# A change to a kernel

A Trainium2 kernel in Tile for eight cores. Each change is traced through the code before it is run; then its result is given, and at the end why.

## The inputs

From the reference program:

~~~python
D_MODEL = 1024
BATCH = 1
SEQ = 2048
DEPTH = 1
GRID_W = 64
CTX_LEN = 256
ROPE_THETA = 10000.0
Q_BLOCK = 128
EPS = 1e-6
MLA_HEADS = 6
MLA_NOPE = 64
MLA_ROPE = 32
MLA_V = 64
MLA_Q_RANK = 256
MLA_KV_RANK = 128
GQA_HEADS = 6
GQA_KV_HEADS = 2
GQA_HEAD_DIM = 64
CONV_WIDTH = 256
D_FF = 4 * D_MODEL
MLA_OUT = MLA_HEADS * MLA_V
GQA_OUT = GQA_HEADS * GQA_HEAD_DIM
MIX_WIDTH = MLA_OUT + GQA_OUT + CONV_WIDTH
GQA_KV_W = GQA_KV_HEADS * GQA_HEAD_DIM
KV_COLS = MLA_KV_RANK + MLA_ROPE + 2 * GQA_KV_W
Q_COLS = MLA_Q_RANK + GQA_HEADS * GQA_HEAD_DIM
IN_COLS = KV_COLS + Q_COLS + 3 * CONV_WIDTH
ALPHA = (2.0 * DEPTH) ** 0.25
BETA = (8.0 * DEPTH) ** -0.25
N_MOD = 6
kernel_name = "hybrid_mla_gqa_shortconv_dit_trunk"
_drawn_inputs = setup_float32
def setup_float32(seed: int = 0) -> dict:
    key = jax.random.key(0)
    ks = jax.random.split(key, 24)
    nrm = jax.random.normal
    f32 = jnp.float32
    d = D_MODEL
    return {
        "x": nrm(ks[0], (BATCH, SEQ, d), f32),
        "c": nrm(ks[1], (BATCH, d), f32),
        "ctx": nrm(ks[2], (BATCH, CTX_LEN, d), f32),
        "c_ctx": nrm(ks[3], (d,), f32),
        "w_ada": nrm(ks[4], (DEPTH, d, N_MOD * d), f32) * (0.5 * d ** -0.5),
        "b_ada": nrm(ks[5], (DEPTH, N_MOD * d), f32) * 0.01,
        "w_in": nrm(ks[6], (DEPTH, d, IN_COLS), f32) * d ** -0.5,
        "g_cq": 1.0 + 0.1 * nrm(ks[7], (DEPTH, MLA_Q_RANK), f32),
        "w_uq": nrm(ks[8], (DEPTH, MLA_Q_RANK, MLA_HEADS * (MLA_NOPE + MLA_ROPE)), f32) * MLA_Q_RANK ** -0.5,
        "g_ckv": 1.0 + 0.1 * nrm(ks[9], (DEPTH, MLA_KV_RANK), f32),
        "w_ukv": nrm(ks[10], (DEPTH, MLA_KV_RANK, MLA_HEADS * (MLA_NOPE + MLA_V)), f32) * MLA_KV_RANK ** -0.5,
        "g_qn": 1.0 + 0.1 * nrm(ks[11], (DEPTH, GQA_HEAD_DIM), f32),
        "g_kn": 1.0 + 0.1 * nrm(ks[12], (DEPTH, GQA_HEAD_DIM), f32),
        "w_conv": nrm(ks[13], (DEPTH, 3, CONV_WIDTH), f32) * 3.0 ** -0.5,
        "w_o": nrm(ks[14], (DEPTH, MIX_WIDTH, d), f32) * (BETA * MIX_WIDTH ** -0.5),
        "ln1_g": 1.0 + 0.1 * nrm(ks[15], (DEPTH, d), f32),
        "ln1_b": 0.02 * nrm(ks[16], (DEPTH, d), f32),
        "w_mlp1": nrm(ks[17], (DEPTH, d, D_FF), f32) * d ** -0.5,
        "w_mlp2": nrm(ks[18], (DEPTH, D_FF, d), f32) * (BETA * D_FF ** -0.5),
        "ln2_g": 1.0 + 0.1 * nrm(ks[19], (DEPTH, d), f32),
        "ln2_b": 0.02 * nrm(ks[20], (DEPTH, d), f32),
    }
def setup_float32(seed=0):
    import zlib
    import numpy as np
    out = dict(_drawn_inputs(seed))
    spreads = {}
    factors = {'ctx': 8.0,
     'c_ctx': 8.0,
     'b_ada': 6.302,
     'g_cq': 8.0,
     'w_uq': 7.373,
     'g_ckv': 8.0,
     'g_qn': 8.0,
     'g_kn': 8.0,
     'ln1_b': 2.875,
     'ln2_b': 2.957}
    for name, (base, spread) in spreads.items():
        noise = np.random.default_rng([zlib.crc32(name.encode()), seed]).standard_normal(out[name].shape)
        drawn = base * np.exp(spread * noise) if base else spread * noise
        out[name] = __import__('jax').numpy.asarray(drawn.astype(out[name].dtype))
    for name, factor in factors.items():
        out[name] = (out[name] * factor).astype(out[name].dtype)
    return out
def setup_inputs():
    return {k: jnp.asarray(v).astype(jnp.bfloat16) for k, v in setup_float32(0).items()}
~~~

## The kernel

This version passes the check below. Parts that the changes do not touch are left out, as marked.

~~~python
import numpy as np
import concourse.bass as bass
import concourse.tile as tile
from concourse import mybir
BF = mybir.dt.bfloat16
FH = mybir.dt.float16
F32 = mybir.dt.float32
ACT = mybir.ActivationFunctionType
ALU = mybir.AluOpType
AX = mybir.AxisListType
ALPHA = 2.0 ** 0.25
EPS = 1e-6
# ... lines 13 to 40 left out
def kernel(tc: tile.TileContext, ins: dict, outs: list) -> None:
# ... lines 42 to 53 left out
    with ExitStack() as es:
        cp = es.enter_context(tc.sbuf_pool(name="const", bufs=1))
        big = es.enter_context(tc.sbuf_pool(name="big", bufs=1))
        wk = es.enter_context(tc.sbuf_pool(name="wk", bufs=2))
        ps = es.enter_context(tc.psum_pool(name="ps", bufs=1))
        def S1(shape, dt=F32, name="s1"):
            return ps.tile(shape, dt, tag="s1", bufs=2, name=name)
        def S2(shape, dt=F32, name="s2"):
            return ps.tile(shape, dt, tag="s2", bufs=3, name=name)
        def PV(shape, dt=F32, name="pv"):
            return ps.tile(shape, dt, tag="pv", bufs=1, name=name)
# ... lines 65 to 71 left out
        VCMr = big.tile([32, 8, 390], FH, tag="VCMr", name="VCMr")
# ... lines 73 to 75 left out
        ccr = cp.tile([128, 2], BF, name="ccr")
        wada = big.tile([128, 6144], BF, tag="wada", name="wada")
        cstt = cp.tile([128, 2, 128], FH, name="cstt")
        ident = cstt[:, 0, :]
        swp = cstt[:, 1, :]
        xin = big.tile([128, 2, 1024], BF, tag="xin", name="xin")
        zin = big.tile([32, 1024], BF, tag="KTs", name="zin")
        winA = big.tile([128, 8, 1056], BF, tag="A1", name="winA")
        winB = big.tile([128, 8, 768], BF, tag="A2", name="winB")
        winv = ins["w_in"][0].rearrange("(j p) c -> p j c", p=128)
        prA = cp.tile([48, 128], BF, name="prA")
        prC = cp.tile([5, 128], BF, name="prC")
        prB = cp.tile([22, 128], BF, name="prB")
        rg = cp.tile([128, 2, 256], FH, name="rg")
        rm = cp.tile([96, 2, 256], FH, name="rm")
        wukv = cp.tile([128, 768], BF, name="wukv")
        wuq = cp.tile([128, 2, 576], BF, name="wuq")
# ... lines 93 to 98 left out
        nc.sync.dma_start(xin[:], ins["x"][0].rearrange("(t p) d -> p t d", p=128))
# ... lines 100 to 106 left out
        warm = cp.tile([128, 512], BF, name="warm")
        nc.vector.memset(warm[:], 1.0)
        epsc = cp.tile([128, 2], F32, name="epsc")
        nc.vector.memset(epsc[:, 0:1], EPS)
        nc.vector.memset(epsc[:, 1:2], EPS / ALPHA ** 2)
# ... lines 112 to 122 left out
        def send(k, dst, src, pat):
            return CC.remote_dma_broadcast_einops(dst, src, remote_sem=CC.sems[k], repeat=pat)
        def heat(n):
            w = PV([128, 512], name="wm")
            for _ in range(n):
                nc.tensor.matmul(w[:], lhsT=warm[:, 0:128], rhs=warm[:], start=True, stop=True)
        sc = cp.tile([128, 2], F32, name="sc")
        nc.scalar.activation(sc[:], ccr[:], ACT.Exp, scale=-1.0)
        nc.vector.tensor_scalar(sc[:], sc[:], 1.0, None, op0=ALU.add)
        nc.vector.reciprocal(sc[:], sc[:])
        sh = cp.tile([128, 2], FH, name="sh")
        nc.vector.tensor_tensor(sh[:], sc[:], ccr[:], op=ALU.mult)
        heat(5)
        adp = PV([128, 16, 2], name="adp")
        for t in range(16):
            nc.tensor.matmul(adp[:, t, :], lhsT=wada[:, t * 128:(t + 1) * 128], rhs=sh[:], start=True, stop=True)
        heat(3)
# ... lines 140 to 154 left out
        identb = cp.tile([128, 128], BF, name="identb")
        nc.vector.tensor_copy(identb[:], ident)
        PAD16 = 33632256.0
        KTs = big.tile([96, 6, 288], FH, tag="KTs2", name="KTs")
        KGs = big.tile([64, 2, 288], FH, tag="KGs", name="KGs")
        VGs = big.tile([128, 2, 2, 65], FH, tag="VGs", name="VGs")
        VMs = big.tile([128, 2, 6, 65], FH, tag="VMs", name="VMs")
        VCGs = big.tile([32, 2, 65], FH, tag="VCGs", name="VCGs")
        VCMs = big.tile([32, 6, 65], FH, tag="VCMs", name="VCMs")
        QT = big.tile([128, 6, 256], FH, tag="QT", name="QT")
        QG = big.tile([128, 6, 256], FH, tag="QG", name="QG")
        AM = [cp.tile([128, 2, 128], FH, name=f"AM{i}") for i in range(2)]
# ... lines 167 to 171 left out
        nc.vector.memset(QT[96:128], 0.0)
        for i in range(2):
            nc.vector.memset(AM[i][:], 0.0)
        def pad(e, K, r0):
            e.memset(K[r0:128].rearrange("p h c -> p (h c)").bitcast(F32), PAD16)
# ... lines 177 to 180 left out
        for q in range(2):
            tp = S1([128, 4, 256], BF, name="tp")
            tps.append(tp)
            for jj in range(4):
                j = q * 4 + jj
                for t in range(2):
                    nc.tensor.transpose(tp[:, jj, t * 128:(t + 1) * 128], xin[:, t, j * 128:(j + 1) * 128], identb[:])
        tpc = S2([128, 8, 32], BF, name="tpc")
        for j in range(8):
            nc.tensor.transpose(tpc[:, j, :], zin[:, j * 128:(j + 1) * 128], identb[0:32, 0:32])
        pps = PV([128, 64], BF, name="pps")
        nc.tensor.transpose(pps[:, 0:48], prA[:], identb[0:48, 0:48])
# ... lines 193 to 195 left out
        nc.vector.tensor_scalar(pT[:, 8:16], pT[:, 8:16], 1.0, None, op0=ALU.add)
        heat(7)
        ppc = PV([128, 64], BF, name="ppc")
        nc.tensor.transpose(ppc[:, 0:5], prC[:], identb[0:5, 0:5])
# ... lines 200 to 202 left out
        nc.vector.tensor_reduce(Mx[:].rearrange("p t c -> p (t c)"), M1[:].rearrange("p r f -> p f r"), AX.X, ALU.add)
        nc.vector.tensor_tensor(Mx[:], Mx[:], bT[:, 0:16].unsqueeze(2).to_broadcast([128, 16, 2]), op=ALU.add)
        uT = big.tile([128, 8, 288], FH, tag="uT", name="uT")
        ct = wk.tile([128, 8, 32], F32, tag="t1", name="ct")
        JO = [0, 4, 1, 5, 2, 6, 3, 7]
        for j in JO:
            tp = tps[j // 4]
            jj = j % 4
            if j < 4:
                nc.vector.tensor_scalar(uT[:, j, 0:256], tp[:, jj, :], Mx[:, 8 + j, 0:1], Mx[:, j, 0:1], op0=ALU.mult, op1=ALU.add)
            else:
                nc.scalar.activation(uT[:, j, 0:256], tp[:, jj, :], ACT.Identity, scale=Mx[:, 8 + j, 0:1], bias=Mx[:, j, 0:1])
            if j == 0:
                nc.vector.tensor_tensor(ct[:], tpc[:], Mx[:, 8:16, 1:2].to_broadcast([128, 8, 32]), op=ALU.mult)
                nc.vector.tensor_tensor(uT[:, :, 256:288], ct[:], Mx[:, 0:8, 1:2].to_broadcast([128, 8, 32]), op=ALU.add)
        def proj(ps_ap, c0, n, rows=288):
            for k, j in enumerate(JO):
                l = winA[:, j, c0:c0 + n] if c0 < 1056 else winB[:, j, c0 - 1056:c0 - 1056 + n]
                nc.tensor.matmul(ps_ap, lhsT=l, rhs=uT[:, j, 0:rows], start=(k == 0), stop=(k == 7))
        def square(pp, rows):
            sq = wk.tile([128, rows], F32, tag="sq", bufs=3, name="sq")
            nc.scalar.activation(sq[:], pp, ACT.Square)
            return sq
        def stat(sqs, onesm, rows, mk):
            st = mk([128, rows], name="st")
            for i, sq in enumerate(sqs):
                nc.tensor.matmul(st[:], lhsT=onesm, rhs=sq[:], start=(i == 0), stop=(i == len(sqs) - 1))
            return st
        def rstd(st, n, rows):
            r = wk.tile([128, rows], F32, tag="rstd", bufs=3, name="rstd")
            nc.scalar.activation(r[:], st[:], ACT.Ln, scale=1.0 / n, bias=epsc[:, 0:1])
            nc.scalar.activation(r[:], r[:], ACT.Exp, scale=-0.5)
            return r
        nc.vector.tensor_copy(pC[:], ppc[:, 0:5])
        nc.vector.tensor_scalar(gqs[:, 0:1], pC[:, 2:3], 0.125, None, op0=ALU.mult)
        nc.vector.tensor_scalar(gqs[:, 1:3], pC[:, 3:5], float(96 ** -0.5), None, op0=ALU.mult)
        gk = S2([128, 288], name="gk")
        proj(gk[:], 160, 128)
        sqg = square(gk[:], 288)
        vg = S1([128, 3, 128], name="vg")
        def vgt(t):
            nn = 128 if t < 2 else 32
            for j in range(8):
                nc.tensor.matmul(vg[0:nn, t, :], lhsT=uT[:, j, t * 128:t * 128 + nn], rhs=winA[:, j, 288:416], start=(j == 0), stop=(j == 7))
        def sendK(k, K, Ks):
            n1 = send(k, K[:, :, 0:2048].rearrange("p h (r c) -> p h r c", r=8), Ks[:, :, 0:256], "R p h f -> S p h R f")
            n2 = send(k, K[:, :, 2048:2304].rearrange("p h (r c) -> p h r c", r=8), Ks[:, :, 256:288], "R p h f -> S p h R f")
            CC.wait_inc(CC.sems[k], n1 + n2, acquire=[K])
        def sendV(k, V, Vs, VCr, VCs):
            n1 = send(k, V[:].rearrange("p r t c -> p r (t c)"), Vs[:].rearrange("p t h c -> p (t h c)"), "R p f -> S p R f")
            n2 = send(k, VCr[:], VCs[:].rearrange("p h c -> p (h c)"), "R p f -> S p R f")
            CC.wait_inc(CC.sems[k], n1 + n2, acquire=[V[:], VCr[:]])
        VCG = big.tile([128, 2, 130], FH, tag="VCG", name="VCG")
        VCM = big.tile([128, 2, 390], FH, tag="VCM", name="VCM")
        gqA = S1([128, 2, 512], name="gqA")
# ... lines 258 to 260 left out
        def gq_proj(jj):
            if jj == 2:
                gqp[2] = S2([128, 256], name="gq2")[:]
            proj(gqp[jj], 672 + jj * 128, 128, rows=256)
            sqq.append(square(gqp[jj], 256))
        gqn = [None] * 3
        rq_ = [None] * 3
        def gq_fin(jj, st):
            rq_[jj] = rstd(st, 64, 256)
        def gq_nrm(jj):
            gqn[jj] = wk.tile([128, 256], FH, tag="gqn", bufs=2, name="gqn")
            nc.vector.scalar_tensor_tensor(gqn[jj][:], gqp[jj], gqs[:, 0:1], rq_[jj][:], op0=ALU.mult, op1=ALU.mult)
        def gq_rope(jj):
            rq = S2([128, 256], name="rq")
            nc.tensor.matmul(rq[:], lhsT=swp, rhs=gqn[jj][:], start=True, stop=True)
            t1 = wk.tile([128, 256], F32, tag="t1", name="t1")
            t2 = wk.tile([128, 256], F32, tag="t2", name="t2")
            nc.gpsimd.tensor_tensor(t1[:], gqn[jj][:], rg[:, 0, :], op=ALU.mult)
            nc.vector.tensor_tensor(t2[:], rq[:], rg[:, 1, :], op=ALU.mult)
            for i in range(2):
                q = slice(i * 64, i * 64 + 64)
                nc.vector.tensor_tensor(QG[0:64, jj * 2 + i, :], t1[q], t2[q], op=ALU.add)
        gq_proj(0)
        stg = stat([sqg], bonesf[:], 288, PV)
        r_g = rstd(stg, 64, 288)
        gkn = wk.tile([128, 288], FH, tag="gkn", bufs=1, name="gkn")
        nc.vector.scalar_tensor_tensor(gkn[:], gk[:], pC[:, 1:2], r_g[:], op0=ALU.mult, op1=ALU.mult)
        vgt(0)
        st0 = stat([sqq[0]], bonesf[:], 256, S2)
        rot = PV([128, 256], name="rot")
        nc.tensor.matmul(rot[:], lhsT=swp, rhs=gkn[:, 0:256], start=True, stop=True)
        t1 = wk.tile([128, 256], F32, tag="t1", name="t1")
        t2 = wk.tile([128, 256], F32, tag="t2", name="t2")
        nc.vector.tensor_tensor(t1[:], gkn[:, 0:256], rg[:, 0, :], op=ALU.mult)
        for h in range(2):
            nc.scalar.copy(KGs[0:64, h, 256:288], gkn[h * 64:h * 64 + 64, 256:288])
        gq_fin(0, st0)
        gq_proj(1)
        nc.vector.tensor_tensor(t2[:], rot[:], rg[:, 1, :], op=ALU.mult)
        for h in range(2):
            q = slice(h * 64, h * 64 + 64)
            nc.vector.tensor_tensor(KGs[0:64, h, 0:256], t1[q], t2[q], op=ALU.add)
# ... lines 303 to 308 left out
        st1 = stat([sqq[1]], bonesf[:], 256, PV)
        nc.scalar.copy(VCGs[:, :, 0:64], vg[0:32, 2, :].rearrange("p (h c) -> p h c", h=2))
        gq_fin(1, st1)
        nc.scalar.copy(VGs[:, :, :, 0:64], vg[:, 0:2, :].rearrange("p t (h c) -> p t h c", h=2))
# ... lines 313 to 323 left out
        st2 = stat([sqq[2]], bonesf[:], 256, PV)
        gq_fin(2, st2)
        ck = S2([128, 288], name="ck")
        proj(ck[:], 0, 128)
        sqc = square(ck[:], 288)
        ckn = big.tile([128, 288], FH, tag="ckn", name="ckn")
        kps = wk.tile([96, 288], FH, tag="kps", bufs=1, name="kps")
        kpr = wk.tile([96, 288], FH, tag="kpr", bufs=1, name="kpr")
        wuv = wukv[:].rearrange("p (h c) -> p h c", c=128)[:, :, 64:128]
        cqn = big.tile([128, 2, 256], FH, tag="cqn", name="cqn")
        X = {}
        def m_stat():
            stc = stat([sqc], onesf[:], 288, PV)
            X["rc"] = rstd(stc, 128, 288)
        def m_kp():
            kp = S2([128, 288], name="kp")
            proj(kp[64:96, :], 128, 32)
            nc.scalar.copy(kps[64:96], kp[64:96, :])
        def m_ckn():
            nc.vector.scalar_tensor_tensor(ckn[:], ck[:], pC[:, 0:1], X["rc"][:], op0=ALU.mult, op1=ALU.mult)
        def m_kpr():
            rot2 = PV([128, 256], name="rot2")
            nc.tensor.matmul(rot2[64:96, :], lhsT=swp[64:96, 64:96], rhs=kps[64:96, 0:256], start=True, stop=True)
            u1 = wk.tile([96, 256], F32, tag="t1", name="u1")
            u2 = wk.tile([96, 256], F32, tag="t2", name="u2")
            nc.gpsimd.tensor_tensor(u1[64:96], kps[64:96, 0:256], rm[64:96, 0, :], op=ALU.mult)
            nc.vector.tensor_tensor(u2[64:96], rot2[64:96, :], rm[64:96, 1, :], op=ALU.mult)
            nc.vector.tensor_tensor(kpr[64:96, 0:256], u1[64:96], u2[64:96], op=ALU.add)
            nc.scalar.copy(kpr[64:96, 256:288], kps[64:96, 256:288])
        def m_kn(h):
            kn = S2([128, 288], name="kn")
            nc.tensor.matmul(kn[0:64, :], lhsT=wukv[:, h * 128:h * 128 + 64], rhs=ckn[:], start=True, stop=True)
            nc.scalar.copy(KTs[0:64, h, :], kn[0:64, :])
        def m_pe(i):
            nc.scalar.copy(KTs[64:96, 3 * i:3 * i + 3, :], kpr[64:96, :].unsqueeze(1).to_broadcast([32, 3, 288]))
            sendK(3 + 2 * i, KT2[i][0:96], KTs[:, 3 * i:3 * i + 3, :])
        def m_vp(t):
            nn = 128 if t < 2 else 32
            vp = S2([128, 6, 64], name="vp")
            nc.tensor.matmul(vp[0:nn], lhsT=ckn[:, t * 128:t * 128 + nn], rhs=wuv, start=True, stop=True)
            nc.scalar.copy(VMs[:, t, :, 0:64] if t < 2 else VCMs[:, :, 0:64], vp[0:nn])
# ... lines 365 to 368 left out
        def q_cq(i):
            cqp[i] = S2([128, 256], name="cq")[:]
            proj(cqp[i], 416 + i * 128, 128, rows=256)
            X["sq%d" % i] = square(cqp[i], 256)
        def q_stat():
            stq = stat([X["sq0"], X["sq1"]], onesf[:], 256, PV)
            X["rq"] = rstd(stq, 256, 256)
        def q_cqn():
            for i in range(2):
                nc.vector.scalar_tensor_tensor(cqn[:, i, :], cqp[i], gqs[:, 1 + i:2 + i], X["rq"][:], op0=ALU.mult, op1=ALU.mult)
        mixT = big.tile([128, 8, 256], FH, tag="mixT", name="mixT")
        prx = big.tile([128, 2, 258], FH, name="prx")
        pr = prx[:, :, 1:257]
        cbs = big.tile([128, 2, 256], FH, name="cbs")
        chs = [None, None]
        def conv_a(j):
            a = S2([128, 256], name="cva")
            proj(a[:], 1056 + j * 128, 128, rows=256)
            chs[j] = wk.tile([128, 256], F32, tag="sq", bufs=3, name="chs")
            nc.scalar.copy(chs[j][:], a[:])
        def conv_b(j):
            a = S2([128, 256], name="cvc")
            proj(a[:], 1568 + j * 128, 128, rows=256)
            nc.vector.tensor_tensor(pr[:, j, :], a[:], chs[j][:], op=ALU.mult)
        def conv_c(j):
            b = S2([128, 256], name="cvb")
            proj(b[:], 1312 + j * 128, 128, rows=256)
            nc.scalar.copy(cbs[:, j, :], b[:])
# ... lines 397 to 403 left out
        def ada2(q):
            if q == 0:
                ad2["p"] = S2([128, 32], name="adp2")
# ... lines 407 to 409 left out
            if q == 1:
                nc.scalar.copy(ad2["s"][:], ad2["p"][:])
                n = send(6, M2[:], ad2["s"][:], "R p f -> S p R f")
                CC.wait_inc(CC.sems[6], n, acquire=[M2[:]])
        def mq(h):
            qp = S2([128, 256], name="qp")
            for i in range(2):
                nc.tensor.matmul(qp[0:96, :], lhsT=wuq[:, i, h * 96:(h + 1) * 96], rhs=cqn[:, i, :], start=(i == 0), stop=(i == 1))
            nc.scalar.copy(QT[0:96, h, :], qp[0:96, :])
        def mq_rope(h):
            rq = S2([128, 256], name="rqm")
            nc.tensor.matmul(rq[64:96, :], lhsT=swp[64:96, 64:96], rhs=QT[64:96, h, :], start=True, stop=True)
            t1 = wk.tile([96, 256], F32, tag="t1", name="t1")
            t2 = wk.tile([96, 256], F32, tag="t2", name="t2")
            nc.gpsimd.tensor_tensor(t1[64:96], QT[64:96, h, :], rm[64:96, 0, :], op=ALU.mult)
            nc.vector.tensor_tensor(t2[64:96], rq[64:96, :], rm[64:96, 1, :], op=ALU.mult)
            nc.gpsimd.tensor_tensor(QT[64:96, h, :], t1[64:96], t2[64:96], op=ALU.add)
        W = {}
        def load(nm, tag, shape, src):
            W[nm] = big.tile(shape, BF, tag=tag, name=nm)
            nc.sync.dma_start(W[nm][:], src)
        pB = cp.tile([128, 22], F32, name="pB")
        def params2():
            pps2 = S2([128, 64], BF, name="pps2")
            nc.tensor.transpose(pps2[:, 0:22], prB[:], identb[0:22, 0:22])
            nc.scalar.copy(pB[:], pps2[:, 0:22])
        Mv = cp.tile([128, 32], F32, name="Mv")
        uA = cp.tile([128, 8], F32, name="uA")
        uB = cp.tile([128, 8], F32, name="uB")
        Mvh = cp.tile([128, 32], FH, name="Mvh")
        def mods():
            nc.vector.tensor_reduce(Mv[:], M2[:].rearrange("p r f -> p f r"), AX.X, ALU.add)
            nc.vector.tensor_tensor(Mv[:], Mv[:], pT[:, 16:48], op=ALU.add)
            nc.vector.tensor_copy(Mvh[:], Mv[:])
            t14 = cp.tile([128, 8], F32, name="t14")
            nc.vector.tensor_scalar(t14[:], Mv[:, 16:24], 1.0, None, op0=ALU.add)
            nc.vector.tensor_tensor(uA[:], t14[:], pB[:, 6:14], op=ALU.mult)
            nc.vector.tensor_tensor(uB[:], t14[:], pB[:, 14:22], op=ALU.mult)
            nc.vector.tensor_tensor(uB[:], uB[:], Mv[:, 8:16], op=ALU.add)
        rows = {}
        def bcrow(ci, nm, half, sc_):
            if half == 0:
                rows[nm] = big.tile([128, 1024], FH, tag=nm, name=nm)
            p = S2([128, 512], name="bcp")
            for j in range(4):
                jj = ci * 8 + half * 4 + j
                nc.tensor.matmul(p[:, j * 128:(j + 1) * 128], lhsT=Mvh[:, jj:jj + 1].to_broadcast([128, 128]), rhs=ident, start=True, stop=True)
            nc.scalar.activation(rows[nm][:, half * 512:(half + 1) * 512], p[:], ACT.Copy, scale=sc_)
        def conv_pool():
            nc.gpsimd.tensor_copy(prx[:, :, 0], HB[:, bass.ds(pidv, 1), 2:4].rearrange("p o c -> p (o c)"))
            nc.gpsimd.tensor_copy(prx[:, :, 257], HB[:, bass.ds(pidv + 2, 1), 0:2].rearrange("p o c -> p (o c)"))
            for j in range(2):
                acc = wk.tile([128, 256], F32, tag="t1", name="acc")
                tmp = wk.tile([128, 256], F32, tag="t2", name="tmp")
                nc.gpsimd.tensor_scalar(acc[:], prx[:, j, 0:256], pB[:, j:j + 1], None, op0=ALU.mult)
                for w in range(1, 3):
                    nc.gpsimd.tensor_scalar(tmp[:], prx[:, j, w:w + 256], pB[:, 2 * w + j:2 * w + j + 1], None, op0=ALU.mult)
                    nc.gpsimd.tensor_tensor(acc[:], acc[:], tmp[:], op=ALU.add)
                nc.gpsimd.tensor_tensor(mixT[:, 6 + j, :], acc[:], cbs[:, j, :], op=ALU.mult)
        def fold(eng, w, a, row):
            eng.tensor_tensor(w[:, a, :].bitcast(FH), w[:, a, :], rows[row][:], op=ALU.mult)
        def load_early():
            load("wo", "A2", [128, 8, 1024], ins["w_o"][0].rearrange("(j p) c -> p j c", p=128))
        def load_ln():
            W["lnr"] = big.tile([128, 4, 1024], BF, tag="VCMr", name="lnr")
            for i, nm in enumerate(["ln1_g", "ln1_b", "ln2_g", "ln2_b"]):
                nc.sync.dma_start(W["lnr"][:, i, :], ins[nm][0].partition_broadcast(128))
            for i in range(2):
                nc.gpsimd.tensor_scalar(W["lnr"][:, i, :].bitcast(FH), W["lnr"][:, i, :], ALPHA, None, op0=ALU.mult)
        T = {}
        def at(step, f, *args):
            T.setdefault(step, []).append((f, args))
        at(0, mq, 4)
        at(1, mq, 5)
        for h in range(6):
            at(2 + 3 * h, mq_rope, h)
        at(0, load, "w1q0", "A1", [128, 8, 1024], w1v[:, :, 0:1024])
        at(3, conv_a, 1)
        at(5, conv_b, 1)
        at(7, conv_c, 1)
        at(9, halo)
        at(10, load_early)
        at(11, params2)
        at(19, ada2, 0)
        at(21, ada2, 1)
        at(22, ccs.close)
        at(22, load, "w2x", "wada", [128, 6, 1024], w2v[:, 0:6, :])
        at(23, conv_pool)
        at(38, mods)
        for half in range(2):
            at(39 + 2 * half, bcrow, 0, "m2", half, 1.0 / ALPHA)
            at(43 + 2 * half, bcrow, 3, "m5", half, 1.0)
        for j in range(8):
            at(47, lambda j=j: fold(nc.gpsimd, W["wo"], j, "m2"))
        for j in range(6):
            at(48, lambda j=j: fold(nc.gpsimd, W["w2x"], j, "m5"))
        at(56, load, "w2k", "KG", [128, 4, 1024], w2v[:, 6:10, :])
        at(57, load_ln)
        for j in range(4):
            at(58, lambda j=j: fold(nc.gpsimd, W["w2k"], j, "m5"))
        at(85, load, "w1q1", "B1", [128, 8, 1024], w1v[:, :, 1024:2048])
        O = big.tile([128, 2, 768], FH, tag="uT", name="O")
        order = list(range(6, 12)) + list(range(6))
        def hd(h):
            if h >= 6:
                g = h - 6
                return QG, g, KG, g // 3, 64, VG, VCG, g // 3
            return QT, h, KT2[h // 3], h % 3, 96, VM, VCM, h
        mxs = {}
        dq = []
        def p1_chunk(n):
            idx, c6 = divmod(n, 6)
            if idx >= 12:
                return
            Q, qi, K, ki, kd, _, _, _ = hd(order[idx])
            t, c = divmod(c6, 3)
            if c6 == 0:
                mxs[idx] = wk.tile([128, 2, 3], F32, tag="mx", bufs=3, name="mx")
            mx = mxs[idx]
            s = S1([128, 1024], name="s")
            l = Q[:, qi, t * 128:(t + 1) * 128]
# ... lines 531 to 537 stand in the diff
                nc.vector.tensor_scalar(A[:, :, kd], nm[:], 0.0625, None, op0=ALU.mult)
                nc.vector.scalar_tensor_tensor(A[:, :, kd + 1], nm[:], 0.0625, A[:, :, kd], op0=ALU.mult, op1=ALU.subtract)
            elif dq:
                dq.pop(0)()
        def p1_fin(idx):
            if idx >= 12:
                return
            Q, qi, K, ki, kd, _, _, _ = hd(order[idx])
            A = AM[0 if kd == 64 else 1]
            mt = S2([128, 2, 128], name="mt")
# ... lines 548 to 554 stand in the diff
            h = order[idx]
            _, _, _, _, _, V, VC, vi = hd(h)
            if g == 0:
                pvs[idx] = PV([128, 2, 65], name="pv")
            pv = pvs[idx]
            P = Ps[idx]
            for e in range(2):
                kt = 2 * g + e
                v = V[:, kt // 2, kt % 2, vi * 65:vi * 65 + 65] if kt < 16 else VC[:, kt - 16, vi * 65:vi * 65 + 65]
                for t in range(2):
                    nc.tensor.matmul(pv[:, t, :], lhsT=P[:, kt, t * 128:(t + 1) * 128], rhs=v, start=(kt == 0 and t == 0), stop=(kt == 17), skip_group_check=True)
            if g == 8:
                pe = wk.tile([128, 2, 65], F32, tag="pe", name="pe")
                nc.scalar.copy(pe[:], pv[:])
                rc = wk.tile([128, 2], F32, tag="rc", name="rc")
                dq.append(lambda: nc.vector.reciprocal(rc[:], pe[:, :, 64]))
                def onorm():
                    for t in range(2):
                        nc.vector.tensor_scalar(O[:, t, h * 64:h * 64 + 64], pe[:, t, 0:64], rc[:, t:t + 1], None, op0=ALU.mult)
                dq.append(onorm)
        def tail_pair(j):
            tp = S2([128, 256], FH, name="tpo")
# ... lines 577 to 582 stand in the diff
                1: [lambda: gq_rope(2), lambda: q_cq(0)],
                2: [m_ckn, m_kpr, lambda: q_cq(1)],
                3: [lambda: m_kn(0), q_stat, lambda: m_kn(1)],
                4: [lambda: m_kn(2), lambda: m_pe(0), q_cqn, lambda: m_vp(0), lambda: m_vp(1)],
                5: [lambda: m_vp(2), m_v, lambda: conv_a(0)],
                6: [lambda: m_kn(3), lambda: m_kn(4), lambda: m_kn(5), lambda: m_pe(1)],
                7: [lambda: p1_fin(0), lambda: conv_b(0), lambda: mq(0), lambda: mq(1)],
                8: [lambda: conv_c(0), lambda: mq(2), lambda: mq(3)],
            }
            for n in range(LEAD):
                p1_chunk(n)
                for f in PRO.get(n, ()):
# ... lines 595 to 605 stand in the diff
                        Ps[idx] = big.tile([128, 18, 256], FH, tag="P", bufs=2, name="P")
                    s = S2([128, 2, 256], name="sT")
                    for e in range(2):
# ... lines 609 to 715 stand in the diff
                load("w2c", "B1", [128, 6, 1024], w2v[:, 26:32, :])
                w2m += [(W["w2c"], a) for a in range(6)]
            if f >= 11:
                fold(nc.vector, *w2m[f - 1], "m5")
        fold(nc.vector, *w2m[31], "m5")
        OUTs = big.tile([128, 2, 1024], BF, tag="mixT", name="OUTs")
        OUTr = [big.tile([128, 8, 1024], BF, tag=g, name="OUTr") for g in ("C", "B2")]
        zf = big.tile([128, 1024], FH, tag="xin", name="zf")
        for t in range(2):
            y = S1([128, 1024], name="y2")
            st = wk.tile([128, 2, 6], F32, tag="bst", name="bst")
# ... lines 727 to 743 stand in the diff
            ov = out[0].rearrange("(r t p) d -> t p r d", t=2, p=128)
            nc.sync.dma_start(ov[t][0:64], OUTr[t][0:64])
            nc.scalar.dma_start(ov[t][64:128], OUTr[t][64:128])
        man.close()
~~~

## The check

Each version is built for the chip and then run in the instruction-level simulator with its race detector on. The run must end, and the outputs must be finite and agree with the reference within bounds. A version can fail by a data race, a semaphore race, a deadlock, NaN or inf, wrong values, a read of memory that it has not written, or a refusal by the build. The simulator fills memory that was never written with NaN and refuses most reads of bytes that still belong to an earlier tile. Tile gives a tile its slot at its first write; tiles of one tag take their slots in the order in which the code first writes them, while other ready work may be reordered; a deadlock over slots is found when the kernel is built.

## Change 1, to the kernel above

~~~diff
--- before.py
+++ after.py
@@ -531,7 +531,13 @@
             nc.tensor.matmul(s[:, 0:512], lhsT=l, rhs=K[:, ki, c * 768:c * 768 + 512], start=True, stop=True)
             nc.tensor.matmul(s[:, 512:768], lhsT=l, rhs=K[:, ki, c * 768 + 512:c * 768 + 768], start=True, stop=True)
             nc.vector.tensor_reduce(mx[:, t, c:c + 1], s[:, 0:768], AX.X, ALU.max)
-            if c6 == 5:
+            if idx == 11 and c == 2:
+                A = AM[t]
+                nm = wk.tile([128, 2], F32, tag="nm", bufs=3, name="nm")
+                nc.vector.tensor_reduce(nm[:, 0:1], mx[:, t, :], AX.X, ALU.max, negate=True)
+                nc.vector.tensor_scalar(A[:, t, 96:97], nm[:, 0:1], 0.0625, None, op0=ALU.mult)
+                nc.vector.scalar_tensor_tensor(A[:, t, 97:98], nm[:, 0:1], 0.0625, A[:, t, 96:97], op0=ALU.mult, op1=ALU.subtract)
+            elif c6 == 5:
                 A = AM[0 if kd == 64 else 1]
                 nm = wk.tile([128, 2], F32, tag="nm", bufs=3, name="nm")
                 nc.vector.tensor_reduce(nm[:], mx[:], AX.X, ALU.max, negate=True)
@@ -548,7 +554,12 @@
             for t in range(2):
                 nc.tensor.matmul(mt[:, t, :], lhsT=A[:, t, :], rhs=ident, start=True, stop=True)
             nc.scalar.copy(Q[kd:kd + 2, qi, :], mt[kd:kd + 2].rearrange("p t c -> p (t c)"))
+        def p1_fin11(t):
+            mt = S2([128, 128], name="mt")
+            nc.tensor.matmul(mt[:], lhsT=AM[t][:, t, :], rhs=ident, start=True, stop=True)
+            nc.scalar.copy(QT[96:98, order[11], t * 128:(t + 1) * 128], mt[96:98, :])
         LEAD = 9
+        NS = 8
         Ps = {}
         pvs = {}
         def pv_group(idx, g):
@@ -577,6 +588,94 @@
             for t in range(2):
                 nc.tensor.transpose(tp[:, t * 128:(t + 1) * 128], O[:, t, j * 128:(j + 1) * 128], ident)
             nc.scalar.copy(mixT[:, j, :], tp[:])
+        jorder = [6, 7, 3, 4, 5, 0, 1, 2]
+        X["u2T"] = big.tile([128, 8, 256], FH, tag="KTs2", name="u2T")
+        ys = []
+        mvs = [wk.tile([128, 4], F32, tag="bmv", name="bmv") for t in range(2)]
+        zns = [big.tile([128, 1024], FH, tag="zn%d" % t, name="zn") for t in range(2)]
+        def y_new(t):
+            ys.append(S1([128, 1024], name="y"))
+        def y_part(t, c, k):
+            cs_ = slice(c * 512, (c + 1) * 512)
+            if k == 0:
+                nc.tensor.matmul(ys[t][:, cs_], lhsT=identb[:], rhs=xin[:, t, cs_], start=True, stop=False)
+            else:
+                j = jorder[k - 1]
+                nc.tensor.matmul(ys[t][:, cs_], lhsT=mixT[:, j, t * 128:(t + 1) * 128], rhs=W["wo"][:, j, cs_].bitcast(FH), start=False, stop=(k == 8))
+        def stats(y, mv, st, ec):
+            nc.vector.bn_aggr(mv[:, 0:2], st[:])
+            nc.scalar.activation(mv[:, 2:3], mv[:, 1:2], ACT.Ln, bias=epsc[:, ec:ec + 1])
+            nc.scalar.activation(mv[:, 3:4], mv[:, 2:3], ACT.Exp, scale=-0.5)
+        def norm_v(t):
+            for c in range(2):
+                cs_ = slice(c * 512, (c + 1) * 512)
+                nc.vector.tensor_scalar(zns[t][:, cs_], ys[t][:, cs_], mvs[t][:, 0:1], mvs[t][:, 3:4], op0=ALU.subtract, op1=ALU.mult)
+        def norm(t, y, mv, dst):
+            nc.vector.scalar_tensor_tensor(mv[:, 2:3], mv[:, 0:1], -1.0, mv[:, 3:4], op0=ALU.mult, op1=ALU.mult)
+            nc.vector.tensor_scalar(dst[0], y[:, 0:512], mv[:, 0:1], mv[:, 3:4], op0=ALU.subtract, op1=ALU.mult)
+            nc.scalar.activation(dst[1], y[:, 512:1024], ACT.Identity, scale=mv[:, 3:4], bias=mv[:, 2:3])
+        def ustage(t):
+            q = slice(t * 128, (t + 1) * 128)
+            for half in range(2):
+                tp = S2([128, 4, 128], FH, name="tpu")
+                for jj in range(4):
+                    j = half * 4 + jj
+                    nc.tensor.transpose(tp[:, jj, :], zns[t][:, j * 128:(j + 1) * 128], ident)
+                for jj in range(4):
+                    j = half * 4 + jj
+                    if half:
+                        nc.scalar.activation(X["u2T"][:, j, q], tp[:, jj, :], ACT.Identity, scale=uA[:, j:j + 1], bias=uB[:, j:j + 1])
+                    else:
+                        nc.vector.tensor_scalar(X["u2T"][:, j, q], tp[:, jj, :], uA[:, j:j + 1], uB[:, j:j + 1], op0=ALU.mult, op1=ALU.add)
+        def axrow(t):
+            nc.gpsimd.tensor_tensor(X["ax1"][:, t, :], zns[t][:], W["lnr"][:, 0, :].bitcast(FH), op=ALU.mult)
+            nc.gpsimd.tensor_tensor(X["ax1"][:, t, :], X["ax1"][:, t, :], W["lnr"][:, 1, :].bitcast(FH), op=ALU.add)
+        def mlp1(f, q0, qn):
+            wt = W["w1q%d" % (f // 8)]
+            fo = (f % 8) * 128
+            hp = S2([128, 256], name="hp")
+            for j in range(8):
+                nc.tensor.matmul(hp[:, 0:qn], lhsT=wt[:, j, fo:fo + 128], rhs=X["u2T"][:, j, q0:q0 + qn], start=(j == 0), stop=(j == 7))
+            rl = wk.tile([128, 256], BF, tag="rl", bufs=3, name="rl")
+            nc.scalar.activation(rl[:, 0:qn], hp[:, 0:qn], ACT.Relu)
+            nc.vector.tensor_tensor(X["rT"][f // 16][:, f % 16, q0:q0 + qn], rl[:, 0:qn], rl[:, 0:qn], op=ALU.mult)
+        def bns(t):
+            st = wk.tile([128, 2, 6], F32, tag="bst", name="bst")
+            for c in range(2):
+                nc.vector.bn_stats(st[:, c, :], ys[t][:, c * 512:(c + 1) * 512])
+            return st
+        TS = [(t, i, list(range(4 * g, min(4 * g + 4, 18)))) for t in range(2) for i in (10, 11) for g in range(5)]
+        def tail_step(n):
+            if n >= len(TS):
+                return
+            t, i, kts = TS[n]
+            Q, qi, K, ki, kd, _, _, _ = hd(order[i])
+            if t == 0 and kts[0] == 0:
+                Ps[i] = big.tile([128, 18, 256], FH, tag="P", bufs=2, name="P")
+            s = S2([128, 4, 128], name="sT")
+            for e, kt in enumerate(kts):
+                nc.tensor.matmul(s[:, e, :], lhsT=K[:, ki, kt * 128:(kt + 1) * 128], rhs=Q[:, qi, t * 128:(t + 1) * 128], start=True, stop=True)
+            nc.scalar.activation(Ps[i][:, kts[0]:kts[-1] + 1, t * 128:(t + 1) * 128], s[:, 0:len(kts), :], ACT.Exp)
+        def tail_pv(n):
+            if n < 0 or n >= len(TS):
+                return
+            t, i, kts = TS[n]
+            h = order[i]
+            _, _, _, _, _, V, VC, vi = hd(h)
+            if kts[0] == 0:
+                pvs[i] = PV([128, 65], name="pv")
+            pv = pvs[i]
+            for kt in kts:
+                v = V[:, kt // 2, kt % 2, vi * 65:vi * 65 + 65] if kt < 16 else VC[:, kt - 16, vi * 65:vi * 65 + 65]
+                nc.tensor.matmul(pv[:], lhsT=Ps[i][:, kt, t * 128:(t + 1) * 128], rhs=v, start=(kt == 0), stop=(kt == 17))
+            if kts[-1] == 17:
+                rc = wk.tile([128, 2], F32, tag="rc", name="rc")
+                nc.vector.reciprocal(rc[:, 0:1], pv[:, 64:65])
+                nc.vector.tensor_scalar(O[:, t, h * 64:h * 64 + 64], pv[:, 0:64], rc[:, 0:1], None, op0=ALU.mult)
+        def tail_tile(j, t):
+            tp = S2([128, 128], FH, name="tpo")
+            nc.tensor.transpose(tp[:], O[:, t, j * 128:(j + 1) * 128], ident)
+            nc.vector.tensor_copy(mixT[:, j, t * 128:(t + 1) * 128], tp[:])
         if True:
             PRO = {
                 0: [lambda: gq_nrm(2), m_kp, m_stat],
@@ -595,11 +694,11 @@
                     f()
             done = LEAD
             pend = []
-            for step in range(12 * 9 + 2):
+            for step in range(10 * 9 + 2):
                 idx, g = divmod(step, 9)
                 for f, args in T.get(step, ()):
                     f(*args)
-                if idx < 12:
+                if idx < 10:
                     h = order[idx]
                     Q, qi, K, ki, kd, _, _, _ = hd(h)
                     if g == 0:
@@ -609,107 +708,83 @@
                         kt = 2 * g + e
                         nc.tensor.matmul(s[:, e, :], lhsT=K[:, ki, kt * 128:(kt + 1) * 128], rhs=Q[:, qi, :], start=True, stop=True)
                     nc.scalar.activation(Ps[idx][:, 2 * g:2 * g + 2, :], s[:], ACT.Exp)
-                    tgt = LEAD + ((step + 1) * 6) // 9
-                    while done < tgt:
-                        p1_chunk(done)
-                        done += 1
-                        if done % 6 == 0:
-                            pend.append((done // 6 - 1, step + 3))
-                    while pend and pend[0][1] <= step:
-                        p1_fin(pend.pop(0)[0])
+                else:
+                    tail_step(g)
+                tgt = min(69, LEAD + ((step + 1) * 6) // 9) if idx < 10 else 69 + g
+                while done < tgt:
+                    p1_chunk(done)
+                    done += 1
+                    if done % 6 == 0:
+                        pend.append((done // 6 - 1, step + 3))
+                while pend and pend[0][1] <= step:
+                    p1_fin(pend.pop(0)[0])
                 if step >= 2:
                     pidx, pg = divmod(step - 2, 9)
                     pv_group(pidx, pg)
-                if done >= 72 and dq:
-                    dq.pop(0)()
-                if g == 7 and idx >= 2 and idx % 2 == 0 and idx <= 12:
+                if g == 7 and idx >= 2 and idx % 2 == 0:
                     hh = order[idx - 2]
                     tail_pair(hh // 2)
-            while dq:
-                dq.pop(0)()
-            tail_pair(order[10] // 2)
-        lnr = W["lnr"]
-        lnrh = lnr[:, 0:2, :].bitcast(FH)
-        wof = W["wo"][:].bitcast(FH)
+            assert not pend, pend
+            yq = [(t, c, k) for t in range(2) for k in range(8) for c in range(2)]
+            for n in range(2, 22):
+                tail_step(n)
+                if n < 3:
+                    p1_chunk(69 + n)
+                elif n == 3:
+                    y_new(0)
+                if n == 3:
+                    p1_fin11(0)
+                if n == 6:
+                    p1_fin11(1)
+                tail_pv(n - 2)
+                if n == 4:
+                    y_new(1)
+                if n >= 4:
+                    for _ in range(2):
+                        if yq and (yq[0][0] == 0 or n >= 14):
+                            y_part(*yq.pop(0))
+                if n == 6:
+                    tail_pair(order[8] // 2)
+                if n == 13:
+                    tail_tile(2, 0)
+                if n == 14:
+                    y_part(0, 0, 8)
+                    y_part(0, 1, 8)
+                    st0 = bns(0)
+                    nc.vector.bn_aggr(mvs[0][:, 0:2], st0[:])
+                if n == 17:
+                    nc.scalar.activation(mvs[0][:, 2:3], mvs[0][:, 1:2], ACT.Ln, bias=epsc[:, 1:2])
+                    nc.scalar.activation(mvs[0][:, 3:4], mvs[0][:, 2:3], ACT.Exp, scale=-0.5)
+                    norm_v(0)
+            while yq:
+                y_part(*yq.pop(0))
         load("w1q2", "C", [128, 8, 1024], w1v[:, :, 2048:3072])
         load("w1q3", "B2", [128, 8, 1024], w1v[:, :, 3072:4096])
-        u2T = big.tile([128, 8, 256], FH, tag="uT", name="u2T")
-        ax1 = big.tile([128, 2, 1024], FH, tag="QT", name="ax1")
-        jorder = [6, 7, 3, 4, 5, 0, 1, 2]
-        ys = []
-        mvs = [wk.tile([128, 4], F32, tag="bmv", name="bmv") for t in range(2)]
-        zns = [big.tile([128, 1024], FH, tag="zn%d" % t, name="zn") for t in range(2)]
-        def y_mm(t):
-            y = S1([128, 1024], name="y")
-            ys.append(y)
-            for c in range(2):
-                cs_ = slice(c * 512, (c + 1) * 512)
-                nc.tensor.matmul(y[:, cs_], lhsT=identb[:], rhs=xin[:, t, cs_], start=True, stop=False)
-                for k, j in enumerate(jorder):
-                    nc.tensor.matmul(y[:, cs_], lhsT=mixT[:, j, t * 128:(t + 1) * 128], rhs=wof[:, j, cs_], start=False, stop=(k == 7))
-        def stats(y, mv, st, ec):
-            nc.vector.bn_aggr(mv[:, 0:2], st[:])
-            nc.scalar.activation(mv[:, 2:3], mv[:, 1:2], ACT.Ln, bias=epsc[:, ec:ec + 1])
-            nc.scalar.activation(mv[:, 3:4], mv[:, 2:3], ACT.Exp, scale=-0.5)
-        def norm(t, y, mv, dst):
-            nc.vector.scalar_tensor_tensor(mv[:, 2:3], mv[:, 0:1], -1.0, mv[:, 3:4], op0=ALU.mult, op1=ALU.mult)
-            nc.vector.tensor_scalar(dst[0], y[:, 0:512], mv[:, 0:1], mv[:, 3:4], op0=ALU.subtract, op1=ALU.mult)
-            nc.scalar.activation(dst[1], y[:, 512:1024], ACT.Identity, scale=mv[:, 3:4], bias=mv[:, 2:3])
-        def ustage(t):
-            q = slice(t * 128, (t + 1) * 128)
-            for half in range(2):
-                tp = S2([128, 4, 128], FH, name="tpu")
-                for jj in range(4):
-                    j = half * 4 + jj
-                    nc.tensor.transpose(tp[:, jj, :], zns[t][:, j * 128:(j + 1) * 128], ident)
-                for jj in range(4):
-                    j = half * 4 + jj
-                    if half:
-                        nc.scalar.activation(u2T[:, j, q], tp[:, jj, :], ACT.Identity, scale=uA[:, j:j + 1], bias=uB[:, j:j + 1])
-                    else:
-                        nc.vector.tensor_scalar(u2T[:, j, q], tp[:, jj, :], uA[:, j:j + 1], uB[:, j:j + 1], op0=ALU.mult, op1=ALU.add)
-        def axrow(t):
-            nc.gpsimd.tensor_tensor(ax1[:, t, :], zns[t][:], lnrh[:, 0, :], op=ALU.mult)
-            nc.gpsimd.tensor_tensor(ax1[:, t, :], ax1[:, t, :], lnrh[:, 1, :], op=ALU.add)
-        rT = [big.tile([128, 16, 256], BF, tag="P", bufs=2, name="rT") for _ in range(2)]
-        w1q = [W["w1q%d" % i] for i in range(4)]
-        def mlp1(f, q0, qn):
-            wt = w1q[f // 8]
-            fo = (f % 8) * 128
-            hp = S2([128, 256], name="hp")
-            for j in range(8):
-                nc.tensor.matmul(hp[:, 0:qn], lhsT=wt[:, j, fo:fo + 128], rhs=u2T[:, j, q0:q0 + qn], start=(j == 0), stop=(j == 7))
-            rl = wk.tile([128, 256], BF, tag="rl", bufs=3, name="rl")
-            nc.scalar.activation(rl[:, 0:qn], hp[:, 0:qn], ACT.Relu)
-            nc.vector.tensor_tensor(rT[f // 16][:, f % 16, q0:q0 + qn], rl[:, 0:qn], rl[:, 0:qn], op=ALU.mult)
-        def bns(t):
-            st = wk.tile([128, 2, 6], F32, tag="bst", name="bst")
-            for c in range(2):
-                nc.vector.bn_stats(st[:, c, :], ys[t][:, c * 512:(c + 1) * 512])
-            return st
-        y_mm(0)
-        st0 = bns(0)
-        y_mm(1)
-        heat(6)
-        stats(ys[0], mvs[0], st0, 1)
-        st1 = bns(1)
-        norm(0, ys[0], mvs[0], (zns[0][:, 0:512], zns[0][:, 512:1024]))
-        stats(ys[1], mvs[1], st1, 1)
+        X["ax1"] = big.tile([128, 2, 1024], FH, tag="QT", name="ax1")
+        X["rT"] = [big.tile([128, 16, 256], BF, tag="P", bufs=2, name="rT") for _ in range(2)]
         ustage(0)
         axrow(0)
+        tail_tile(2, 1)
+        y_part(1, 0, 8)
+        y_part(1, 1, 8)
+        st1 = bns(1)
+        nc.vector.bn_aggr(mvs[1][:, 0:2], st1[:])
+        mlp1(0, 0, 128)
+        nc.scalar.activation(mvs[1][:, 2:3], mvs[1][:, 1:2], ACT.Ln, bias=epsc[:, 1:2])
+        nc.scalar.activation(mvs[1][:, 3:4], mvs[1][:, 2:3], ACT.Exp, scale=-0.5)
         norm(1, ys[1], mvs[1], (zns[1][:, 0:512], zns[1][:, 512:1024]))
-        for f in range(6):
+        for f in range(1, NS):
             mlp1(f, 0, 128)
         ustage(1)
         axrow(1)
-        for f in range(6):
+        for f in range(NS):
             mlp1(f, 128, 128)
         w2m = [(W["w2x"], a) for a in range(6)] + [(W["w2k"], a) for a in range(4)]
         load("w2a", "A2", [128, 8, 1024], w2v[:, 10:18, :])
         w2m += [(W["w2a"], a) for a in range(8)]
-        for f in range(6, 32):
+        for f in range(NS, 32):
             mlp1(f, 0, 256)
-            if f == 8:
+            if f == NS:
                 load("w2b", "A1", [128, 8, 1024], w2v[:, 18:26, :])
                 w2m += [(W["w2b"], a) for a in range(8)]
             if f == 16:
@@ -727,17 +802,17 @@
             mv = wk.tile([128, 4], F32, tag="bmv", name="bmv")
             for c in range(2):
                 cs_ = slice(c * 512, (c + 1) * 512)
-                nc.tensor.matmul(y[:, cs_], lhsT=ident, rhs=ax1[:, t, cs_], start=True, stop=False)
+                nc.tensor.matmul(y[:, cs_], lhsT=ident, rhs=X["ax1"][:, t, cs_], start=True, stop=False)
                 for f in range(32):
                     tl, a = w2m[f]
-                    nc.tensor.matmul(y[:, cs_], lhsT=rT[f // 16][:, f % 16, t * 128:(t + 1) * 128], rhs=tl[:, a, cs_].bitcast(FH), start=False, stop=(f == 31))
+                    nc.tensor.matmul(y[:, cs_], lhsT=X["rT"][f // 16][:, f % 16, t * 128:(t + 1) * 128], rhs=tl[:, a, cs_].bitcast(FH), start=False, stop=(f == 31))
                 nc.vector.bn_stats(st[:, c, :], y[:, cs_])
             stats(y, mv, st, 0)
             norm(t, y, mv, (zf[:, 0:512], zf[:, 512:1024]))
             for c in range(2):
                 cs_ = slice(c * 512, (c + 1) * 512)
-                nc.vector.tensor_tensor(zf[:, cs_], zf[:, cs_], lnr[:, 2, cs_], op=ALU.mult)
-                nc.vector.tensor_tensor(OUTs[:, t, cs_], zf[:, cs_], lnr[:, 3, cs_], op=ALU.add)
+                nc.vector.tensor_tensor(zf[:, cs_], zf[:, cs_], W["lnr"][:, 2, cs_], op=ALU.mult)
+                nc.vector.tensor_tensor(OUTs[:, t, cs_], zf[:, cs_], W["lnr"][:, 3, cs_], op=ALU.add)
             with tc.collective(replica_groups=RG, shared_outs=[OUTr[t][:]], sems=1) as cl:
                 inc = cl.remote_dma_broadcast_einops(OUTr[t][:], OUTs[:, t, :], remote_sem=cl.sems[0], repeat="R p f -> S p R f")
                 cl.wait_inc(cl.sems[0], inc, acquire=[OUTr[t][:]])
~~~

### Trace

1. The diff, in order.
 - `p1_chunk`: for idx 11 the shift columns are built per t into `AM[t]`, from `mx[:, t, :]`. The `elif dq` pop stays last in the chain.
 - `p1_fin11(t)`: tag s2, writes `QT[96:98, 5, ...]`. `NS = 8`.
 - New helpers. `u2T` moves from tag `uT` to `KTs2`. There are also `y_part`, `norm_v`, `tail_step` (s2, tag `P`), `tail_pv` (tag pv) and `tail_tile`.
 - Main loop: 10*9+2 steps instead of 12*9+2, with a new `tgt`. Both `dq` drains are removed.
 - New tail loop, n = 2..21. Then the MLP is reordered, with `ax1`, `rT` and `u2T` held in `X`.

2. Per-t shift columns. Question: does `AM[0]`, the GQA matrix, spoil idx 11? It was zeroed and holds old values at columns 64 and 65. `p1_fin11` copies only rows 96:98 of the product, which come from columns 96 and 97. Chunk 68 writes them for t=0 in `AM[0]`, and chunk 71 writes them for t=1 in `AM[1]`. The stale columns land in rows 64 and 65, which are not copied. `p1_fin(10)` reads `AM[1]` and is issued at step 88 (step 4), before chunk 71, so Tile orders that write after the read. Closed.

3. `u2T` under `KTs2`. `KTs` is 6*288*2 = 3456 bytes and `u2T` is 8*256*2 = 4096, so the slot grows by 640 bytes. `KTs` is last read by the sends of the prologue, and `u2T` is first written in `ustage(0)`. The move keeps `u2T` off the slot of `O` (tag `uT`), which is still read by `tail_tile(2, 1)` after `ustage(0)`. Closed by that order.

4. Chunk counter of the main loop, by hand. LEAD is 9, so done starts at 9.
 - Step 0: tgt = 9 + 6//9 = 9, no chunk. Step 1: 9 + 12//9 = 10, chunk 9.
 - Step 85: 9 + 516//9 = 66, so chunk 65 runs, done is 66, and pend gets (10, 88). Step 88 pops it, so `assert not pend` holds.
 - Step 89 (idx 9, g 8): min(69, 9 + 540//9) = 69. Done is 69, so chunks 66, 67 and 68 have run.
 - Step 90 (idx 10, g 0): tgt = 69 + 0 = 69, no chunk.
 - Step 91 (g 1): tgt = 70, so `p1_chunk(69)` runs and done is 70. The loop ends here, since range(92) stops at 91.

5. Hand-over to the tail loop. Its first trip is n = 2, and `if n < 3: p1_chunk(69 + n)` gives `p1_chunk(71)`. n = 3 takes the `elif` branch and no other call exists. Question: who runs chunk 70? Steps 90 and 91 gave nothing and chunk 69; n = 2 gives 71. Nobody runs it. Chunk 70 is idx 11, c6 = 4, so t = 1 and c = 1. It is the only writer of `mx[:, 1, 1:2]` in that tile.

6. Consequence. Chunk 66 created the idx 11 tile by `wk.tile([128, 2, 3], F32, tag="mx", bufs=3)`. Chunks 66, 67 and 68 write t = 0, c = 0..2; chunk 69 writes [1, 0]; chunk 71 writes [1, 2]. Then chunk 71, with idx == 11 and c == 2, runs `nc.vector.tensor_reduce(nm[:, 0:1], mx[:, t, :], ...)` with t = 1. It reads three columns, and the middle one was never written under this tile. With three slots, idx 11 takes the slot of idx 8, so those four bytes per partition still belong to the earlier tile. The simulator refuses such a read. Numerically a stale maximum would move the softmax shift, and the read itself is a fault.

7. The removed drains. `pv_group` appends a reciprocal and an `onorm` to `dq` at g == 8. For idx 9 that is step - 2 = 89, so step 91, and within that step it comes after `p1_chunk(69)`. Who pops them? `p1_chunk` pops only in its last `elif`, and chunk 71 takes the first branch. `while dq: dq.pop(0)()` and the `done >= 72` pop are both gone. So head order[9] = 3 never has `O[:, t, 192:256]` written. At n = 6, `tail_pair(order[8] // 2)` is `tail_pair(1)`, which transposes `O` columns 128:256. The upper half is unwritten under `O`, in a slot that held `uT`. This is a second read of bytes not written by their tile, and it is later than step 6.

8. Tail heads. TS has 20 entries: t 0 head i = 10 at 0..4, i = 11 at 5..9, then t 1 at 10..14 and 15..19. `p1_fin11(0)` at n = 3 precedes the first use of `QT[96:98, 5, 0:128]` at n = 5, and `p1_fin11(1)` at n = 6 precedes n = 15. `tail_pv(n - 2)` at n = 2..21 covers 0..19. `pvs[10]` is a fresh PV tile once `pe` of idx 9 has been copied out. `Ps[10]` takes the slot of `Ps[8]`, and `Ps[11]` that of `Ps[9]`, whose last group is read at step 91. These close.

9. PSUM. s1 is two slots of two banks, s2 three banks and pv one, eight in all. `y_part` opens two groups in `ys[t]`, one per bank for c = 0 and 1, each with its own `start`. The Trainium skill's PSUM page makes the zero region one bank, so the two interleaved groups do not clear each other. yq's 16 entries of t = 0 run at n = 4..11 and those of t = 1 at n = 14..21. For t = 0, `mixT` chunk 2 comes from `tail_tile(2, 0)` at n = 13, after `tail_pv(9)` at n = 11, and is read by k = 8 at n = 14. j = 1 (k = 8 at index 7) belongs to jorder[6]; it is read at k = 7, n = 11, after n = 6. Order closes, apart from the content found in step 7.

10. MLP part. `w2x`, `w2k` and `lnr` were loaded at steps 22, 56 and 57. The load at step 85 and steps up to 91 still run within 92 steps, so no scheduled entry of T is lost. `NS` = 8 keeps mlp1(0..7) on `w1q0`, and `w1q1` follows from 8. The load of `w2b` to tag A1 at f == 8 is ordered after reads of `w1q0` by Tile. Nothing here fails.

11. Weighing. The first fault is chunk 71 reducing over `mx[:, 1, 1]`, which nothing wrote in this tile; it follows from fixed Python counting and holds on every schedule. The unpopped `dq` entries for idx 9 then leave head 3 of `O` unwritten before `tail_pair(1)`. Both are reads of bytes without a write under their own name. No earlier build refusal or slot cycle appeared in the printed lines. The forecast is a stop on a read of bytes that this tile never wrote.

Verdict before the run: it reads memory that it has not written, or goes out of bounds (chance of passing: 4 in 100).

### Result

The version read memory that it had not written, or went out of bounds.

~~~text
concourse.bass_interp.WorkerFailure: Worker process crashed during simulation: 1 (exit code 1), 2 (exit code 1), 3 (exit code 1), 4 (exit code 1), 5 (exit code 1), 6 (exit code 1), 7 (exit code 1), 8 (exit code 1)
Worker 1 raised RuntimeError: Attempt to read data for sbuf tensor mx_1962 (id: 180) accessed memory that's potentially conflicting with
- mx_1613 (line 527, id: 164)
(The other workers' errors are in this exception's `raised`, and on stderr.)
~~~

## Trying a fix

Steps 5 and 6 found it: `mx_1962` is the idx 11 tile, `mx_1613` the earlier owner of its slot. A repair needs chunk 70 at step 91, so `tgt` must start one higher. Step 7's unpopped `dq` entries would fault next, in the values of head 3 of `O`; they need a drain before `tail_pair(1)`.

~~~diff
--- before.py
+++ after.py
@@ -711,5 +711,5 @@
                 else:
                     tail_step(g)
-                tgt = min(69, LEAD + ((step + 1) * 6) // 9) if idx < 10 else 69 + g
+                tgt = min(69, LEAD + ((step + 1) * 6) // 9) if idx < 10 else 70 + g
                 while done < tgt:
                     p1_chunk(done)
@@ -726,4 +726,6 @@
                     tail_pair(hh // 2)
             assert not pend, pend
+            while dq:
+                dq.pop(0)()
             yq = [(t, c, k) for t in range(2) for k in range(8) for c in range(2)]
             for n in range(2, 22):
~~~

Step 90 now runs chunk 69 and step 91 chunk 70, so chunk 71 finds all three columns of t = 1 written. `done` ends at 71, so `pend` stays empty. The drain writes head 3 of `O` before n = 6 and adds no tile. Slots and PSUM banks stay as built. What remains is a hidden fault in the tail or the reordered MLP, whose counts appear to close; a pass is likely. Chance of passing: 86 in 100.

The patched version passed the check.

The pass confirms that the two hunks together end the refusal and leave no other fault that the check finds; the patched version was not run on a chip. The patch cures the fault and keeps the tail. The cause's "`tgt` must start one higher" is too strong: calling `p1_chunk(70)` just before chunk 71 at n = 2 would also fill the column. Neither hunk was run alone, so "would fault next" rests on the code.

## Why change 1 failed

The rule is the check's own, printed above: most reads of bytes that still belong to an earlier tile are refused, and tiles of tag `mx` share three slots.

Before the change the prologue ran chunks 0 to 8 and one counter, `done`, handed out chunks 9 to 71 without a gap, and the `done >= 72` pop and the `while dq:` loop emptied the queue. As to `O`, only `onorm` writes the columns of head 3 (in the changed code `tail_pv` writes those of heads 4 and 5), and it counts as a write only once it is popped.

On a chip (not run) the missing column would likely be a stale maximum, shifting the softmax row by row. The failing version also leaves head 3 of `O` without its write. By the code, that gives wrong output on a chip.

The trace in hindsight. The forecast was right. Step 5 decided it with "Nobody runs it", and step 6 foresaw the refusal; the message settles it. The second fault, step 7, is sound by the code: `onorm` of idx 9 stays in `dq`. The failing run stopped before it, and the patched version drains the queue right after `assert not pend, pend`, before `tail_pair(order[8] // 2)`. False is step 9's parenthesis in "j = 1 (k = 8 at index 7)": j = 1 is `jorder[6]`, so k = 7, as the rest of that sentence says, and index 7 with k = 8 is j = 2.

To carry over. When a loop that hands out numbered work is split in two, list the last number of the first part and the first of the second, and find who drains any queue that the removed lines emptied.
